# A change to a kernel

A Trainium2 kernel in Tile. Each change is traced through the code before it is run; then its result is given, and at the end why.

## The inputs

From the reference program:

~~~python
D_MODEL = 2048
BATCH = 1
SEQ = 256
DEPTH = 2
GRID_W = 64
CTX_LEN = 256
N_MIXERS = 3
EXPAND = 2
D_BRANCH = EXPAND * D_MODEL
FNET_GROUPS = 16
FNET_GROUP_DIM = D_BRANCH // FNET_GROUPS
ATTN_HEAD_DIM = 64
ATTN_Q_HEADS = D_BRANCH // ATTN_HEAD_DIM
ATTN_KV_HEADS = 8
ATTN_GROUP = ATTN_Q_HEADS // ATTN_KV_HEADS
WINDOW = 128
ATTN_BLOCK = 128
ROPE_BASE = 10000.0
GMLP_CHUNK = 128
GMLP_GROUPS = 16
GMLP_GROUP_DIM = D_BRANCH // GMLP_GROUPS
EPS = 1e-6
NEG_INF = -1e30
kernel_name = 'hybrid_fnet_swa_gmlp_prefix_dit'
_drawn_inputs = setup_inputs
def setup_inputs(seed: int = 0) -> dict:
    key = jax.random.key(seed)
    ks = jax.random.split(key, 18)
    n_of = [len(range(m, DEPTH, N_MIXERS)) for m in range(N_MIXERS)]
    kvw2 = 2 * ATTN_KV_HEADS * ATTN_HEAD_DIM
    def nrm(k, shape, s):
        return jax.random.normal(k, shape, jnp.float32) * s
    return {
        'x': nrm(ks[0], (BATCH, SEQ, D_MODEL), 1.0),
        'c': nrm(ks[1], (BATCH, D_MODEL), 1.0),
        'ctx': nrm(ks[2], (BATCH, CTX_LEN, D_MODEL), 1.0),
        'c_ctx': nrm(ks[3], (D_MODEL,), 1.0),
        'norm_g': 1.0 + nrm(ks[4], (DEPTH, D_MODEL), 0.02),
        'ada_w': nrm(ks[5], (DEPTH, D_MODEL, 3 * D_MODEL), 0.5 * D_MODEL ** -0.5),
        'ada_b': nrm(ks[6], (DEPTH, 3 * D_MODEL), 0.02),
        'w_out': nrm(ks[7], (DEPTH, D_BRANCH, D_MODEL), D_BRANCH ** -0.5),
        'fnet_w_in': nrm(ks[8], (n_of[0], D_MODEL, 2 * D_BRANCH), D_MODEL ** -0.5),
        'fnet_w_mix': nrm(ks[9], (n_of[0], FNET_GROUPS, FNET_GROUP_DIM, FNET_GROUP_DIM), FNET_GROUP_DIM ** -0.5),
        'attn_w_in': nrm(ks[10], (n_of[1], D_MODEL, 2 * D_BRANCH + kvw2), D_MODEL ** -0.5),
        'attn_sink': nrm(ks[11], (n_of[1], ATTN_Q_HEADS), 0.5),
        'gmlp_w_in': nrm(ks[12], (n_of[2], D_MODEL, 3 * D_BRANCH), D_MODEL ** -0.5),
        'gmlp_w_s': nrm(ks[13], (n_of[2], GMLP_GROUPS, GMLP_CHUNK, GMLP_CHUNK), GMLP_CHUNK ** -0.5),
        'gmlp_b_s': 1.0 + nrm(ks[14], (n_of[2], GMLP_GROUPS, GMLP_CHUNK), 0.02),
        'gmlp_ln_g': 1.0 + nrm(ks[15], (n_of[2], D_BRANCH), 0.02),
        'gmlp_ln_b': nrm(ks[16], (n_of[2], D_BRANCH), 0.02),
        'final_g': 1.0 + nrm(ks[17], (D_MODEL,), 0.02),
    }
def setup_inputs(seed=0):
    import zlib
    import numpy as np
    out = dict(_drawn_inputs(seed))
    spreads = {}
    factors = {'ctx': 4.084, 'norm_g': 8.0, 'ada_b': 4.499, 'attn_sink': 8.0, 'final_g': 2.823}
    for name, (base, spread) in spreads.items():
        noise = np.random.default_rng([zlib.crc32(name.encode()), seed]).standard_normal(out[name].shape)
        drawn = base * np.exp(spread * noise) if base else spread * noise
        out[name] = __import__('jax').numpy.asarray(drawn.astype(out[name].dtype))
    for name, factor in factors.items():
        out[name] = (out[name] * factor).astype(out[name].dtype)
    return out
~~~

## The kernel

This version passes the check below. Parts that the changes do not touch are left out, as marked.

~~~python
from contextlib import ExitStack, nullcontext
import numpy as np
import concourse.bass as bass
import concourse.tile as tile
from concourse import mybir
from concourse._compat import with_exitstack
from concourse.masks import make_identity
F32 = mybir.dt.float32
F32R = mybir.dt.float32r
AF = mybir.ActivationFunctionType
ALU = mybir.AluOpType
AX = mybir.AxisListType
P = 128
D = 2048
KT = D // P
DB = 4096
NB = DB // P
N = 256
G = 16
GD = 256
NE = 6
EPS = 1e-6
@with_exitstack
def tile_dit(ctx: ExitStack, tc: tile.TileContext, a: dict, out: bass.AP):
    nc = tc.nc
    V, S, PE, GP = nc.vector, nc.scalar, nc.tensor, nc.gpsimd
    const = ctx.enter_context(tc.tile_pool(name="const", bufs=1))
    rawp = ctx.enter_context(tc.tile_pool(name="raw", bufs=3))
    wsp = ctx.enter_context(tc.tile_pool(name="ws", bufs=6))
    actp = ctx.enter_context(tc.tile_pool(name="act", bufs=20))
    pp = ctx.enter_context(tc.tile_pool(name="ps", bufs=8, space=bass.MemoryType.PSUM))
    dram = ctx.enter_context(tc.tile_pool(name="dram", bufs=1, space=bass.MemoryType.DRAM))
    def psum():
        return pp.tile([P, 512], F32, tag="ps", name="ps")
    def raw(src, q=None):
        t = rawp.tile([P, D], F32, tag="raw", name="raw")
        n = src.shape[-1]
        last_dma[0] = (q or nc.sync).dma_start(t[:, :n], src).ins
        return t
    last_dma = [None]
    def act(dt=F32):
        return actp.tile([P, 512], dt, tag="act", name="act")
    def cload(name, shape, q=None, pool=const):
        t = pool.tile(shape, F32, tag=name, name=name)
        (q or nc.gpsimd).dma_start(t, a[name])
        return t
    def split(h, l, src):
        S.copy(h, src)
        V.tensor_tensor(l, src, h.bitcast(F32), op=ALU.subtract)
    def ws(name, dt=F32):
        return wsp.tile([P, 1024], dt, tag="ws", name=name)
    def half_split(t, i):
        h, l = ws("wh", F32R), ws("wl", F32R)
        cast[0] = S.copy(h, t[:, i * 1024 : (i + 1) * 1024]).ins
        V.tensor_tensor(l, t[:, i * 1024 : (i + 1) * 1024], h.bitcast(F32), op=ALU.subtract)
        return h, l
    cast = [None]
    def ws_split(t):
        return [half_split(t, i) for i in range(2)]
    def mm3(o, wh, wl, xh, xl, start, stop):
        PE.matmul(o, wh, xh, start=start, stop=False)
        PE.matmul(o, wh, xl, start=False, stop=False)
        return PE.matmul(o, wl, xh, start=False, stop=stop).ins
    epsd = const.tile([P, 1], F32, name="epsd")
    GP.memset(epsd, EPS)
    def root(r, v, t, src, bias=None, between=lambda: None):
        first = S.activation(t, src, AF.Sqrt, bias=epsd if bias is None else bias, scale=1.0 / D).ins
        vi = V.tensor_scalar(v, src, 1.0 / D, EPS if bias is None else bias, op0=ALU.mult, op1=ALU.add).ins
        with tc.issue_after(vi):
            between()
        V.reciprocal(r, t)
        V.tensor_tensor(t, r, r, op=ALU.mult)
        V.scalar_tensor_tensor(t, t, -0.5, v, op0=ALU.mult, op1=ALU.mult)
        return first, V.scalar_tensor_tensor(r, t, 1.5, r, op0=ALU.add, op1=ALU.mult).ins
    ident = const.tile([P, P], F32, name="ident")
    make_identity(nc, ident)
    ones = const.tile([P, 1], F32, name="ones")
    GP.memset(ones, 1.0)
    mhalf = const.tile([P, 4], F32, name="mhalf")
    GP.memset(mhalf, -0.5)
    def bcast_rows(r4, dst):
        o = psum()
        for t in range(4):
            PE.matmul(o[:, t * P : (t + 1) * P], r4[:, t : t + 1].broadcast_to([P, P]), ident, start=True, stop=True)
        S.copy(dst, o)
    gs0 = const.tile([P, KT, 2], F32, name="gs0")
    sh0 = const.tile([P, KT, 2], F32, name="sh0")
    gt0 = const.tile([P, KT, 2], F32, name="gt0")
    gs1 = const.tile([P, KT, 2], F32, name="gs1")
    sh1 = const.tile([P, KT, 2], F32, name="sh1")
    gt1 = const.tile([P, KT, 1], F32, name="gt1")
# ... lines 92 to 95 left out
    root_set = const.tile([P, 1], F32, name="root_set")
    S.activation(root_set, epsd, AF.Sqrt)
    sel = const.tile([P, 2], F32, name="sel")
    V.tensor_reduce(sel, ident.rearrange("p (c s) -> p s c", s=32)[:, 0:2, :], axis=AX.X, op=ALU.add)
    def load_uh(g, kh, ld=raw):
        v = ld(a["wu"][g, kh])[:, : 8 * 2 * 127].rearrange("p (k s c) -> p k s c", k=8, s=2)
        m = wsp.tile([P, 8, 127], F32, tag="ws", name="wm")
        V.tensor_tensor(m, v[:, :, 0, :], v[:, :, 1, :], op=ALU.subtract)
        V.tensor_tensor(v[:, :, 0, :], v[:, :, 0, :], v[:, :, 1, :], op=ALU.add)
        return v[:, :, 0, :], m
    def wf(name, dt=F32):
        return wfp.tile([P, 1024], dt, tag="wf", name=name)
    def split_uh(v, m, nms=("m", "p")):
        fl = {}
        for nm, t in [(nm, {"m": m, "p": v}[nm]) for nm in nms]:
            l, h = (wf(f"w{nm}{x}", F32R)[:, : 8 * 127].rearrange("p (k c) -> p k c", k=8) for x in "lh")
            split(h, l, t)
            fl[nm] = (h, l)
        return fl
    def raw_u(src):
        ucnt[0] += 1
        if ucnt[0] % 4:
            return raw(src)
        t = rawu.tile([P, D], F32, tag="rawu", name="rawu")
        nc.sync.dma_start(t[:, : src.shape[-1]], src)
        return t
    ucnt = [0]
    def load_u(g):
        return [split_uh(*f) for f in [load_uh(g, kh, raw_u) for kh in range(2)]]
    lay0 = ctx.enter_context(ExitStack())
    adap = lay0.enter_context(tc.tile_pool(name="ada", bufs=1))
    hxp = lay0.enter_context(tc.tile_pool(name="hx", bufs=14))
    c32 = adap.tile([P, KT, 32], F32, name="c32")
# ... lines 129 to 131 left out
    def hxt(dt=F32):
        return hxp.tile([P, 512], dt, tag="hx", name="hx")
    def h_tile(k):
        return hxt(F32R) if k in outer else act(F32R)
    r_bc = adap.tile([P, 512], F32, name="r_bc")
# ... lines 137 to 140 left out
    sx = sta.enter_context(tc.tile_pool(name="sx", reuse_waits="tile", bufs=1))
    zd = [dram.tile([P, 512], F32, name=f"zd{b}") for b in range(NE)]
    wu0 = []
    with tc.tile_pool(name="st", reuse_waits="tile", bufs=1, side="right") as st, ExitStack() as sts:
        dm = sx.tile([P, 2, N], F32, name="dm")
        ss = st.tile([P, 4, 4], F32, name="ss")
        rr = st.tile([P, 4], F32, name="rr")
        f0 = st.tile([P, KT, 2], F32, name="f0")
        sh16 = st.tile([P, KT, 2], F32, name="sh16")
# ... lines 150 to 152 left out
        def raw_st(src):
            n = ring[0] % ring[1]
            ring[0] += 1
            if n < 3:
                t = rawp.tile([P, D], F32, tag="raw", name="raw")
            elif n < 5:
                t = st.tile([P, D], F32, tag="raw2", name="raw2", bufs=2)
            else:
                t = r3[0].tile([P, D], F32, tag="raw3", name="raw3")
            load(t[:, : src.shape[-1]], src)
            return t
        def load(dst, src):
            with tc.issue_after(last_dma[0]) if last_dma[0] else nullcontext():
                last_dma[0] = nc.sync.dma_start(dst, src).ins
        extp = []
        def ext(dt=F32):
            return extp[0].tile([P, 512], dt, tag="ext", name="ext")
# ... lines 170 to 174 left out
        def ada_load(n):
            i, which, kg = strips[n]
            adat[n] = raw_st(a["awp"][which, i, kg])
        for t in range(4):
            xn.append(sx.tile([P, D], F32, tag="xn", name="xn", bufs=4))
# ... lines 180 to 186 left out
        def pinned():
            return tc.issue_after(pe_end[0]) if pe_end[0] else nullcontext()
        def square(t, n=2, b=0):
            w = 2048 // n
            for c, f in enumerate((S, V)):
                dump = wsp.tile([P, 1024], F32, tag="ws", name="dump")[:, 0:w]
                x = xn[t][:, (b + c) * w : (b + c + 1) * w]
                o = ss[:, t, b + c : b + c + 1]
                if f is S:
                    S.activation(dump, x, AF.Square, accum_out=o)
                else:
                    V.tensor_tensor_reduce(dump, x, x, 1.0, 0.0, ALU.mult, ALU.add, o)
        def norm(s, between=lambda: None, under=lambda: None):
            q = slice(2 * s, 2 * s + 2)
            s2 = st.tile([P, 2], F32, name=f"s2{s}")
            with tc.issue_after(rend[0]) if s else nullcontext():
                V.tensor_reduce(s2, ss[:, q, 0 : 2 if s else 4], axis=AX.X, op=ALU.add)
            v, r, t = (st.tile([P, 2], F32, name=f"r{n}{s}") for n in "vrt")
            chain = root(r, v, t, s2, None, between)[1]
            dh = sx.tile([P, 2, N], F32R, name=f"dh{s}")
            dl = sx.tile([P, 2, N], F32R, name=f"dl{s}")
# ... lines 208 to 217 left out
        def xsplit(t, c):
            h, l = (sx.tile([P, 512], F32R, tag=f"xs{j}", name=f"xs{j}", bufs=4) for j in range(2))
            split(h, l, xn[t][:, c * 512 : (c + 1) * 512])
            xs[t, c] = (h, l)
        def dft(s, c):
            xv = [xs.pop((2 * s + tt, c)) for tt in range(2)]
            dh, dl = dd[s]
            for kp in (2 * c, 2 * c + 1):
                o = psum()
                for kk in range(2):
                    for tt in range(2):
                        q = slice((kp % 2) * N + kk * P, (kp % 2) * N + (kk + 1) * P)
                        pe_end[0] = mm3(o[:, kk * N : (kk + 1) * N], xv[tt][0][:, q], xv[tt][1][:, q], dh[:, tt, :], dl[:, tt, :], tt == 0, tt == 1)
                rawx[kp][s] = act()
                S.copy(rawx[kp][s], o)
        xT = [[None, None] for _ in range(8)]
        def turn_x(s, kps):
            o = {kp: psum() for kp in kps}
            for tt in range(2):
                for kp in kps:
                    for kk in range(2):
                        pe_end[0] = PE.transpose(o[kp][:, kk * N + tt * P : kk * N + (tt + 1) * P], xn[2 * s + tt][:, (2 * kp + kk) * P : (2 * kp + kk + 1) * P], ident).ins
            return o
        def copy_x(s, kp, o):
            xT[kp][s] = hxt() if kp < 4 else act()
            if kp % 2:
                S.copy(xT[kp][s], o)
            else:
                V.tensor_copy(xT[kp][s], o)
        def x_load(kp):
            t = xT[kp][1] = hxt()
            load(t.rearrange("p (k n) -> p k n", k=2), a["xT"][:, 2 * kp : 2 * kp + 2, N : 2 * N])
# ... lines 250 to 264 left out
        def rows_of(which):
            r = st.tile([P, 512], F32, tag="rows", name="rows")
            S.copy(r, oa.pop(which))
            return r
        def turn():
# ... lines 270 to 276 left out
            mod = st.tile([P, 4, 2], F32, tag="mod", name="mod")
# ... lines 278 to 284 left out
        def z_load(i):
            if i:
                t = [wf("wr"), wf("wr"), (ws if i == 2 else wf)("wr")]
            else:
                t = [sx.tile([P, D], F32, tag="xn", name="xn", bufs=4) for _ in range(2)]
                t = [t[0][:, 0:1024], t[0][:, 1024:2048], t[1][:, 0:1024]]
            for j in range(2):
                load(t[j], a["wz0"][i, :, j * 1024 : (j + 1) * 1024])
            load(t[2].rearrange("p (b c) -> p b c", b=NE - 4), a["wz"][0 : NE - 4, :, i * 512 : (i + 1) * 512].rearrange("b p c -> p b c"))
            return t
        def z_split(i, t):
            h, l = ((wf if i % 2 else ws)(n, F32R) for n in ("wh", "wl"))
            split(h, l, t)
            return h, l
        def z_w(i, t, half):
            p = z_split(i, t[half])
            if half == 0:
                q = z_split(i, t[2])
                zb[i] = [tuple(x[:, b * 512 : (b + 1) * 512] for x in q) for b in range(NE - 4)]
            for j in (2 * half, 2 * half + 1):
                zw[4 * i + j] = [
                    *(tuple(t[:, (j % 2) * 512 + b * P : (j % 2) * 512 + (b + 1) * P] for t in p) for b in range(4)),
                    *(tuple(t[:, j * P : (j + 1) * P] for t in q) for q in zb[i]),
                ]
# ... lines 309 to 311 left out
        def z_x(k):
            h, l = (ext(F32R), ext(F32R)) if k else (hxt(F32R), hxt(F32R))
            for s in range(2):
                q = slice(s * N, (s + 1) * N)
                t = xT[k // 2][s][:, (k % 2) * N : (k % 2 + 1) * N]
                V.scalar_tensor_tensor(t, t, gs0[:, k, s : s + 1], r_bc[:, q], op0=ALU.mult, op1=ALU.mult)
                S.activation(h[:, q], t, AF.Identity, bias=sh0[:, k, s : s + 1])
                z_l[k] = V.scalar_tensor_tensor(l[:, q], t, sh0[:, k, s : s + 1], h[:, q].bitcast(F32), op0=ALU.add, op1=ALU.subtract).ins
            zx[k] = (h, l)
        def z_step(k, bs=range(NE)):
            if not zo:
                zo.extend(psum() for _ in range(NE))
            with pinned():
                for b in bs:
                    pe_end[0] = mm3(zo[b], *zw[k][b], *zx[k], k == 0, k == KT - 1)
            if NE - 1 in bs:
                zx.pop(k)
# ... lines 329 to 408 left out
        wfp = us.enter_context(tc.tile_pool(name="wfp", reuse_waits="tile", bufs=8))
        extp.append(sts.enter_context(tc.tile_pool(name="extp", reuse_waits="tile", bufs=10, side="right")))
        r3.append(sts.enter_context(tc.tile_pool(name="raw3", reuse_waits="tile", bufs=1, side="right")))
        ub = us.enter_context(tc.tile_pool(name="ub", reuse_waits="tile", bufs=1))
        ch = ub.tile([P, 4, P], F32R, name="ch")
        cl = ub.tile([P, 4, P], F32R, name="cl")
        ring[:] = 0, 6
        for i in range(4):
            for j in range(4):
# ... lines 418 to 436 left out
                if i == 2 and j == 2:
                    cst = wsp.tile([P, 4, P], F32, tag="ws", name="cst")
# ... lines 439 to 450 left out
    uc = us.enter_context(tc.tile_pool(name="uc", reuse_waits="tile", bufs=2, side="right"))
    mk = cload("mk", [96, G], pool=adap)
    wsr = wsp.tile([P, 512], F32, tag="ws", name="wsr")
# ... lines 454 to 459 left out
    ua = us.enter_context(tc.tile_pool(name="ua", reuse_waits="tile", bufs=2))
    def load_m(g):
        m = uc.tile([P, 2, GD], F32, tag="m", name="m", bufs=1) if g else wsp.tile([P, 2, GD], F32, tag="ws", name="m")
        (nc.scalar if g else nc.gpsimd).dma_start(m, a["wm"][g])
        mt = wsp.tile([P, 2, GD], F32, tag="ws", name="mt")
        lr = uc.tile([P, 2, GD], F32R, tag="ml", name="ml")
        mh = uc.tile([P, 2, GD], F32R, tag="mh", name="mh")
# ... lines 467 to 477 left out
        pqh = ua.tile([P, 512], F32R, tag="pqh", name="pqh")
        pql = ua.tile([P, 512], F32R, tag="pql", name="pql")
        split(pqh, pql, o)
        sp = ua.tile([96, GD], F32R, tag="sp", name="sp")
# ... lines 482 to 485 left out
    fd = [dram.tile([P, 512], F32, name=f"fd{b}") for b in range(NB)]
    rawu = us.enter_context(tc.tile_pool(name="rawu", reuse_waits="tile", bufs=1))
    up = us.enter_context(tc.tile_pool(name="up", reuse_waits="tile", bufs=2))
    asp = up.tile([96, 2, 130], F32R, name="asp", bufs=1)
    for g in range(G):
        w = load_u(g) if g else wu0
        if g == 0:
            am = []
            for i in range(2):
                mh = up.tile([P, 2, P], F32R, name=f"mh{i}", bufs=1)
                ml = up.tile([P, 2, P], F32R, name=f"ml{i}", bufs=1)
# ... lines 497 to 503 left out
        def part(xs, ks=range(KT)):
            for nm, c0, c1 in xs:
                if nm not in oa:
                    oa[nm] = psum()[0:127, 0 : 2 * (c1 - c0)].rearrange("p (s j) -> p s j", s=2)
            for k in ks:
                for nm, c0, c1 in xs:
                    wh, wl = w[k // 8][nm]
                    h, l = hx[k]
                    mm3(oa[nm], wh[:, k % 8, :], wl[:, k % 8, :], h[:, :, c0:c1], l[:, :, c0:c1], k == 0, k == KT - 1)
# ... lines 513 to 517 left out
        if g == 0:
# ... lines 519 to 522 left out
            osl = up.tile([32, 2, 130], F32, name="osl", bufs=1)
            S.copy(osl, o2[32:64])
            osp = up.tile([32, 2, 130], F32, name="osp", bufs=1)
# ... lines 526 to 537 left out
        ph = up.tile([127, 2, 130], F32R, tag="aph", name="aph")
        pl = up.tile([127, 2, 130], F32R, tag="apl", name="apl")
        split(ph, pl, oa["p"])
        def mix(g=g, mh=mh, ml=ml, ph=ph, pl=pl, pqh=pqh, pql=pql, sp=sp):
            for db in range(2):
# ... lines 543 to 551 left out
                gsb = up.tile([P, 2, P], F32, tag="gsb", name="gsb")
                S.copy(gsb, gv)
                ft = up.tile([P, 2, N], F32, tag="ft", name="ft")
# ... lines 555 to 561 left out
    def ada_done(i):
        layer, which, dst = ((0, 2, gt0), (1, 1, gs1), (1, 0, sh1), (1, 2, gt1))[i]
        ns = dst.shape[-1]
        V.tensor_tensor(dst, acc[:, i, 0, :, 0:ns], acc[:, i, 1, :, 0:ns], op=ALU.add)
        V.tensor_tensor(dst, dst, adab[:, layer, which, :, 0:ns], op=ALU.add)
        if (layer, which) == (1, 1):
            V.scalar_tensor_tensor(dst, dst, 1.0, ng[:, 1], op0=ALU.add, op1=ALU.mult)
    def ada_jobs():
        for pieces in ((0,), (1, 2, 3)):
            for kh in range(2):
                cb = adat.tile([P, 2, 1024], F32, tag="cb", name="cb")
# ... lines 573 to 589 left out
    adat = lay0.enter_context(tc.tile_pool(name="adat", bufs=1))
    junk = adat.tile([P, 1024], F32, name="junk")
    acc = adat.tile([P, 4, 2, KT, 2], F32, name="acc")
    with tc.tile_pool(name="yp", reuse_waits="tile", bufs=32) as ypool:
        ys = []
        for b in range(NB):
            y = ypool.tile([P, 512], F32, tag="y", name="y")
# ... lines 597 to 599 left out
        def make_hs(k):
            xt = act()
            hs_end[2] = nc.gpsimd.dma_start(xt, a["xT"][:, k, :]).ins
            h, l = h_tile(k), h_tile(k)
            for s in range(2):
                q = slice(s * N, (s + 1) * N)
                t = xt[:, q]
                V.scalar_tensor_tensor(t, t, gs0[:, k, s : s + 1], r_bc[:, q], op0=ALU.mult, op1=ALU.mult)
                hs_end[1] = S.activation(h[:, q], t, AF.Identity, bias=sh0[:, k, s : s + 1]).ins
                hs_end[0] = V.scalar_tensor_tensor(l[:, q], t, sh0[:, k, s : s + 1], h[:, q].bitcast(F32), op0=ALU.add, op1=ALU.subtract).ins
            hs.append((h, l))
        with tc.tile_pool(name="zp", reuse_waits="tile", bufs=2) as zp:
            def z_out(b, o):
                y = ys[b]
                z = zp.tile([P, 512], F32, tag="z", name="z")
                S.activation(z, o, AF.Silu)
                V.tensor_tensor(y, y, z, op=ALU.mult)
                if b >= NE + 4:
                    with tc.issue_after(hs_end[0]) if b < NE + 8 else nullcontext():
                        for _ in range(2 if b % 4 == 2 else 1):
                            next(ada)
            o4 = [psum() for _ in range(4)]
            for kg in range(4):
                wr = rawp.tile([P, D], F32, tag="raw", name="raw")
# ... lines 624 to 641 left out
            for b in range(NE):
                z = zp.tile([P, 512], F32, tag="z", name="z")
# ... lines 644 to 658 left out
        def y_split0(i):
            for j in range(2):
                h, l = hxt(F32R), hxt(F32R)
                split(h, l, ys[i % 16 * 2 + j])
                yy[i, j] = (h, l)
# ... lines 664 to 686 left out
        for i in range(32):
# ... lines 688 to 700 left out
            if i == 31:
                kv_raw = raw(a["wkv"][0])
                kv_h = wsp.tile([P, 1024], F32R, tag="ws", name="wh")
                kv_l = wsp.tile([P, 1024], F32R, tag="ws", name="wl")
# ... lines 705 to 713 left out
    x1d = dram.tile([2, P, D], F32, name="x1d")
    gated = dram.tile([1, D], F32, name="gated")
    vd = dram.tile([8, 32, 16, 64], F32, name="vd")
    def x1_turn(tb, c):
        o = psum()
        for j in range(4):
            p_end[0] = PE.transpose(o[:, j * P : (j + 1) * P], x1[c * 4 + j][:, tb * P : (tb + 1) * P], ident).ins
        turned.append((tb, c, o))
    def x1_out(tb, c, o, pool=None):
        t = pool.tile([P, 512], F32, tag="xo", name="xo", bufs=4) if pool else act()
        S.copy(t, o)
        nc.scalar.dma_start(x1d[tb, :, c * 512 : (c + 1) * 512], t)
# ... lines 726 to 728 left out
    gr = const.tile([KT, P], F32, name="gr")
# ... lines 730 to 737 left out
        for _ in range(2):
# ... lines 739 to 744 left out
    qr, qv, qt = (const.tile([P, 4], F32, name=f"q{n}") for n in "rvt")
# ... lines 746 to 750 left out
        for _ in range(2):
            x1_out(*turned.pop(0))
    with tc.issue_after(p_end[0]):
        for tb in range(2):
# ... lines 755 to 765 left out
        for tb in range(2):
            x1_turn(tb, 3)
    lay0.close()
    l1c = ctx.enter_context(tc.tile_pool(name="l1c", reuse_waits="tile", bufs=1))
# ... lines 770 to 772 left out
    nsink = l1c.tile([P, 64], F32, name="nsink")
    V.tensor_scalar(nsink, sink, -1.0, None, op0=ALU.mult)
    def roped(dst, src, tb, pool, tag="rt", eng=V):
        t2 = pool.tile([P, 512], F32, tag=tag, name="rt")
        sv = src.rearrange("p (h d) -> p h d", d=64)
        eng.tensor_tensor(dst.rearrange("p (h d) -> p h d", d=64), sv, rope[:, 0, tb, :].unsqueeze(1).broadcast_to([P, 8, 64]), op=ALU.mult)
        s4 = src.rearrange("p (h a t i) -> p h a t i", a=2, t=2, i=16)
        t4 = t2.rearrange("p (h a t i) -> p h a t i", a=2, t=2, i=16)
        sn = rope[:, 1, tb, :].rearrange("p (a t i) -> p a t i", a=2, t=2)
        for t in range(2):
            eng.tensor_tensor(t4[:, :, :, t, :], s4[:, :, :, 1 - t, :], sn[:, :, t, :].unsqueeze(1).broadcast_to([P, 8, 2, 16]), op=ALU.mult)
        eng.tensor_tensor(dst, dst, t2, op=ALU.add)
    with tc.tile_pool(name="h1", reuse_waits="tile", bufs=16) as h1p:
        hx1 = []
        kT = []
        with tc.tile_pool(name="kvp", reuse_waits="tile", bufs=2) as kvp:
            hc1 = []
            for k in range(KT):
                hx = h1p.tile([P, 512], F32R, tag="h1", name="h1")
                hc = kvp.tile([P, 512], F32R, tag="h1c", name="h1c", bufs=16)
                t = kvp.tile([P, 512], F32, tag="ht", name="ht")
# ... lines 794 to 821 left out
            for tb in range(4):
                t = kvp.tile([P, 512], F32, tag="v", name="v", bufs=4)
# ... lines 824 to 826 left out
                t = kvp.tile([P, 512], F32, tag="kr", name="kr", bufs=4)
# ... lines 828 to 841 left out
        oA, curw, kg1, yh = [], [None], [0], []
        with tc.tile_pool(name="ye", reuse_waits="tile", bufs=6) as yep, ExitStack() as ats:
            at = ats.enter_context(tc.tile_pool(name="at", reuse_waits="tile", bufs=2))
# ... lines 845 to 847 left out
            def w1_next():
                n = kg1[0]
                kg1[0] += 1
                if n % 2 == 0:
                    raw1[0] = raw(a["wo1a"][n // 2])
                return half_split(raw1[0], n % 2)
            def y_split(k):
                if k < 6:
                    t = yep.tile([P, 512], F32R, tag='ye', name='ye')
                elif k < 14 or 26 <= k < 28:
                    t = act(F32R)
                else:
                    t = (h1p if k < 26 else fin[0]).tile([P, 512], F32R, tag="h1" if k < 26 else "ys", name="ys", bufs=16 if k < 26 else 6)
                split(t[:, 0:N], t[:, N : 2 * N], y1[k // 2][:, (k % 2) * N : (k % 2 + 1) * N])
                yh.append(t)
            def o1_step(k, os_, wh, wl):
                while len(yh) <= min(k + 2, NB - 1) and (len(yh) < 28 or fin):
                    y_split(len(yh))
                for tb in range(2):
                    mm3(os_[tb], yh[k][:, tb * P : (tb + 1) * P], yh[k][:, N + tb * P : N + (tb + 1) * P], wh, wl, k == 0, k == NB - 1)
            now, posts, rests, turns = [-1], [], [], {}
            def prep_kk(hk):
                kkh = at.tile([P, 512], F32R, tag="kkh", name="kkh")
                kkl = at.tile([P, 512], F32R, tag="kkl", name="kkl")
                b = (hk % 2) * 64
                src = kT[hk // 2][b : b + 64, :]
                with tc.issue_after(kk_hold[0]) if hk < 2 else nullcontext():
                    for c in (0, 64):
                        S.copy(kkh[c : c + 64, :], src)
                for c in (0, 64):
                    (GP if hk else V).tensor_tensor(kkl[c : c + 64, :], src, kkh[b : b + 64, :].bitcast(F32), op=ALU.subtract)
                kk[hk] = (kkh, kkl)
            def finish_q(hk, oq):
                qr = []
                for tb in range(2):
                    t = act()
                    if hk == 0:
                        roped(t, oq[tb], tb, actp, "act")
                    else:
                        t0 = act()
                        S.copy(t0, oq[tb])
                        roped(t, t0, tb, actp, "act", GP)
                    qr.append(t)
                if now[0] < 0:
# ... lines 892 to 898 left out
            def q_turn(p2, qr):
                o = psum()
                for pr in range(2):
                    for tb in range(2):
                        c = (p2 * 2 + pr) * P
                        PE.transpose(o[:, (pr * 2 + tb) * P : (pr * 2 + tb + 1) * P], qr[tb][:, c : c + P], ident)
                return o
            def q_cast(hk, p2, o):
                qa = at.tile([P, 512], F32R, tag="qa", name="qa")
                qb = at.tile([P, 512], F32R, tag="qb", name="qb")
                S.copy(qa[0:64, :], o[0:64, :])
                S.copy(qb[64:128, :], o[64:128, :])
                def low():
                    V.tensor_tensor(qa[64:128, :], o[0:64, :], qa[0:64, :].bitcast(F32), op=ALU.subtract)
                    V.tensor_tensor(qb[0:64, :], o[64:128, :], qb[64:128, :].bitcast(F32), op=ALU.subtract)
                qq[hk, p2] = (qa, qb)
                second(low)
            def units():
# ... lines 917 to 923 left out
                for kind, n in order:
                    if kind == "q":
                        oq = []
                        for kg in range(4):
                            for i in range(2):
                                yield kind, n, kg * 2 + i, oq
                    elif kind == "o":
                        yield kind, n, 0, None
                    else:
# ... lines 933 to 940 left out
            def prep(u):
                kind, n, i, _ = u
                if kind == "o":
                    if i == 1:
                        return None
                    return w1_next()
                src = (kind, n, i // 2)
                if src not in raws1:
                    raws1[src] = raw(a["wq"][n, i // 2] if kind == "q" else a["wz1"][n])
                return half_split(raws1[src], i % 2)
            ready = {}
            def w_cast(n):
                if n >= len(ulist) or n in ready:
                    return
                kind, b, i, _ = ulist[n]
# ... lines 956 to 960 left out
                else:
# ... lines 962 to 964 left out
                    t, i = raws1[src], i % 2
                h = ws("wh", F32R)
                cast[0] = S.copy(h, t[:, i * 1024 : (i + 1) * 1024]).ins
                ready[n] = [h, None, t[:, i * 1024 : (i + 1) * 1024]]
            def w_low(n):
                if n < len(ulist) and ready[n][1] is None:
                    ready[n][1] = ws("wl", F32R)
                    V.tensor_tensor(ready[n][1], ready[n][2], ready[n][0].bitcast(F32), op=ALU.subtract)
            def w_prep(n):
                w_cast(n)
                w_low(n)
            def second(f):
                if now[0] < 0:
                    f()
                else:
                    rests.append((now[0], f))
            def post(f):
                if now[0] < 0:
                    f()
                else:
                    posts.append((now[0] + 1, f))
            def emit_unit():
# ... lines 987 to 993 left out
                if kind == "o":
                    if n == 0 and i == 0:
                        oA.extend([psum(), psum()])
                    for i in range(2):
                        o1_step(n * 2 + i, oA, *(t[:, i * 512 : (i + 1) * 512] for t in w))
                    return
                wh, wl = w
                if kind == "q":
                    if i == 0:
                        o += [psum(), psum()]
                    for j in range(2):
                        k = i * 2 + j
                        q = slice(j * 512, (j + 1) * 512)
                        for tb in range(2):
                            mm3(o[tb], hx1[k][:, tb * P : (tb + 1) * P], hx1[k][:, N + tb * P : N + (tb + 1) * P], wh[:, q], wl[:, q], k == 0, k == KT - 1)
                    if i == 7:
                        post(lambda: finish_q(n, o))
                else:
                    if i == 0:
                        o.append(psum())
                    for k in range(i * 8, i * 8 + 8):
                        q = slice((k % 8) * P, (k % 8 + 1) * P)
                        for part in (0, 1) if k < KT - 1 else (1, 0):
                            if part == 0:
                                PE.matmul(o[0], wh[:, q], hx1[k], start=k == 0, stop=k == KT - 1)
                            else:
                                PE.matmul(o[0][:, 0:N], wl[:, q], hx1[k][:, 0:N], start=False, stop=False)
                    if i == 1:
                        post(lambda: finish_z(n, o[0]))
            def finish_z(n, o):
                if n % 4 == 0:
                    szs[n // 4] = at.tile([P, 4, N], F32, tag="th", name="th", bufs=1)
                th = szs[n // 4][:, n % 4, :]
                zs = at.tile([P, N], F32, tag="zs", name="zs", bufs=3)
                S.copy(zs, o[:, N : 2 * N])
                def total():
                    V.tensor_tensor(zs, o[:, 0:N], zs, op=ALU.add)
                    S.activation(th, zs, AF.Tanh, scale=0.5)
                    rests.append((now[0] + 1, lambda: V.scalar_tensor_tensor(th, th, 1.0, zs, op0=ALU.add, op1=ALU.mult)))
                second(total)
# ... lines 1034 to 1047 left out
            def s_max(i):
                so = hds[i]
                mx = at.tile([P, 2], F32, tag="mx", name="mx")
                for tb in range(2):
                    V.tensor_tensor_reduce(so[tb], so[tb], mask[:, tb, :], -0.125, nsink[:, i : i + 1], ALU.add, ALU.min, mx[:, tb : tb + 1])
                hds[i] = mx, so
            def s_exp(i):
                mx, so = hds[i]
                pt = at.tile([P, 2, 512], F32, tag="p", name="p")
                sm = at.tile([P, 2], F32, tag="sm", name="sm")
                es = at.tile([P, 2], F32, tag="es", name="es")
                for tb in range(2):
                    S.activation(pt[:, tb, :], so[tb], AF.Exp, bias=mx[:, tb : tb + 1], scale=-1.0, accum_out=sm[:, tb : tb + 1])
                S.activation(es, mx, AF.Exp, bias=sink[:, i : i + 1])
                hds[i] = pt, sm, es
            def s_norm(i):
                pt, sm, es = hds.pop(i)
                V.tensor_tensor(sm, sm, es, op=ALU.add)
                V.reciprocal(sm, sm)
                for tb in range(2):
                    S.activation(pt[:, tb, :], pt[:, tb, :], AF.Copy, scale=sm[:, tb : tb + 1])
                pts[i] = pt
            pall = at.tile([P, 2, 16, 4, 2, 32], F32, tag="pall", name="pall", bufs=1)
            vrep = [None]
            def load_v(hk):
                vrep[0] = at.tile([P, 16, 64], F32, tag="vr", name="vr", bufs=1)
                for b in range(4):
                    nc.gpsimd.dma_start(vrep[0][b * 32 : b * 32 + 32], vd[hk])
            def x_turn(i):
                V.transpose(pall[:, i % 2, :, i // 2 % 4].rearrange("p b t i -> p t b i"), pts.pop(i).rearrange("p t (b j) -> p t b j", j=32))
            def stage_o(oo, half):
                for b in range(half * 8, half * 8 + 8):
                    for hh in range(2):
                        for g in range(4):
                            q = slice(g * 32, g * 32 + 32)
                            PE.matmul(oo[g][hh * 64 : hh * 64 + 64, 0:N], vrep[0][q, b, :], pall[q, hh, b].rearrange("p k t i -> p (k t i)"), start=b == 0, stop=b == 15)
            def emit_y(hk, oo):
                th = szs.pop(hk)
                for p2 in range(2):
                    y1.append(act())
                    for g in range(4):
                        dst, z = (x.rearrange("p k (t g i) -> p k t g i", t=2, g=4)[:, :, :, g, :] for x in (y1[-1].rearrange("p (k n) -> p k n", k=2), th[:, p2 * 2 : p2 * 2 + 2]))
                        src = oo[g][:, p2 * P : (p2 + 1) * P].rearrange("p (k t i) -> p k t i", k=2, t=2)
                        V.scalar_tensor_tensor(dst, src, 0.5, z, op0=ALU.mult, op1=ALU.mult)
# ... lines 1092 to 1099 left out
            def run(jobs):
                for p in [p for p in jobs if p[0] <= now[0]]:
                    jobs.remove(p)
                    p[1]()
            early = (16, 24, 32, 40, 48, 56)
            share = (1, 2, 2, 2, 2, 2, 2, 2)
            with tc.manual_schedule(engines=engines):
# ... lines 1107 to 1113 left out
                for i in range(64):
                    now[0], m = i, share[i % 8] + (i > 61 or i == 2)
                    oo = None
                    s_max(i)
# ... lines 1118 to 1127 left out
                    run(rests)
                    if i % 8 == 0 and i:
                        oo = [psum() for _ in range(4)]
                        stage_o(oo, 0)
# ... lines 1132 to 1138 left out
                    if i in early:
                        while len(yh) < 2 * early.index(i) + 2:
                            y_split(len(yh))
                    for _ in range(m - 1):
                        w_low(pos[0] + 2)
# ... lines 1144 to 1155 left out
            with tc.tile_pool(name="fin", reuse_waits="tile", bufs=1) as fp:
                fin.append(fp)
                gbc = fp.tile([P, D], F32, name="gbc")
                nc.gpsimd.dma_start(gbc, gated.broadcast_to([P, D]))
                x2 = []
                for tb in range(2):
                    x2.append([act() for _ in range(4)])
                    for c in range(4):
                        nc.gpsimd.dma_start(x2[tb][c], x1d[tb, :, c * 512 : (c + 1) * 512])
                fg = fp.tile([P, D], F32, name="fg")
                nc.gpsimd.dma_start(fg, a["fg"].broadcast_to([P, D]))
                ss = fp.tile([P, 10], F32, name="ss")
                def evac(tb, cb, o):
                    q, t, x = slice(cb * 512, (cb + 1) * 512), act(), x2[tb][cb]
                    V.tensor_tensor(t, o, gbc[:, q], op=ALU.mult)
                    V.tensor_tensor(x, x, t, op=ALU.add)
                    S.activation(t, x, AF.Square, accum_out=ss[:, tb * 4 + cb : tb * 4 + cb + 1])
                    GP.tensor_tensor(x, x, fg[:, q], op=ALU.mult)
                def part(tb, j, o):
                    q, t, x = slice(1536 + j * 256, 1792 + j * 256), act()[:, 0:256], x2[tb][3][:, j * 256 : (j + 1) * 256]
                    V.tensor_tensor(t, o, gbc[:, q], op=ALU.mult)
                    V.tensor_tensor(x, x, t, op=ALU.add)
                    S.activation(t, x, AF.Square, accum_out=ss[:, 8 + j : 9 + j])
                def known(tb, w, src, b):
                    t = fp.tile([P, 1], F32, tag=f"kn{w}{tb}", name="kn")
                    if w > 1:
                        V.tensor_reduce(t, src, axis=AX.X, op=ALU.add)
                        src = t
                    u = fp.tile([P, 1], F32, tag=f"ku{w}{tb}", name="ku")
                    V.tensor_scalar(u, src, 1.0 / D, b, op0=ALU.mult, op1=ALU.add)
                    return u
                for k in range(28, NB, 2):
                    w = w1_next()
                    for i in range(2):
# ... lines 1190 to 1193 left out
                for kg in range(16):
                    w = ws_split(raw(a["wo1b"][kg]))
                    for j in range(2):
                        k = kg * 2 + j
                        wh, wl = w[j]
                        for tb in range(2):
                            for c in range(2):
                                q = slice(c * 512, (c + 1) * 512)
                                mm3(o[tb][c], yh[k][:, tb * P : (tb + 1) * P], yh[k][:, N + tb * P : N + (tb + 1) * P], wh[:, q], wl[:, q], k == 0, k == NB - 1)
                for tb in range(2):
                    for c in range(2):
                        evac(tb, 1 + c, o[tb][c])
                o = [psum() for _ in range(2)]
                def step(k, tb, wh, wl, q=slice(0, 512)):
                    mm3(o[tb][:, q], yh[k][:, tb * P : (tb + 1) * P], yh[k][:, N + tb * P : N + (tb + 1) * P], wh[:, q], wl[:, q], k == 0, k == (NB - 1, NB - 5)[tb])
                def finish(tb, col, base):
                    r, v, t = (fp.tile([P, 1], F32, name=f"f{n}{tb}") for n in "rvt")
                    root(r, v, t, ss[:, col : col + 1], base)
                    if tb:
                        scale(0, first[0], (0, 1, 3))
                        scale(1, r, (2, 0, 3, 1))
                    else:
                        scale(0, r, (2,))
                        first.append(r)
                first = []
                def scale(tb, r, cs):
                    for c in cs:
                        t = x2[tb][c]
                        if c == 3 and tb:
                            V.scalar_tensor_tensor(t, t, r, fg[:, c * 512 : (c + 1) * 512], op0=ALU.mult, op1=ALU.mult)
                        elif c == 2 or tb and c == 1:
                            V.tensor_scalar(t, t, r, None, op0=ALU.mult)
                        else:
                            S.activation(t, t, AF.Copy, scale=r)
                        (nc.scalar if tb and c == 1 else nc.sync).dma_start(out[tb * P : (tb + 1) * P, c * 512 : (c + 1) * 512], t)
                held = []
                for kg in range(8):
                    t = raw(a["wo1c"][kg])
                    if kg < 5:
                        w = [(h[:, q], l[:, q]) for h, l in ws_split(t) for q in (slice(0, 512), slice(512, 1024))]
                    else:
                        w = []
                        for i in range(2):
                            if kg * 2 + i < 13:
                                for j in range(2):
                                    h, l = act(F32R), act(F32R)
                                    split(h, l, t[:, (i * 2 + j) * 512 : (i * 2 + j + 1) * 512])
                                    w.append((h, l))
                            else:
                                h, l = half_split(t, i)
                                w += [(h[:, q], l[:, q]) for q in (slice(0, 512), slice(512, 1024))]
                    for j in range(4):
                        step(kg * 4 + j, 0, *w[j])
                        if kg < 5:
                            step(kg * 4 + j, 1, *w[j])
                        else:
                            held.append((kg * 4 + j, w[j]))
                evac(0, 3, o[0])
                base = [known(tb, 3, ss[:, tb * 4 : tb * 4 + 3], EPS) for tb in range(2)]
                S.activation(ss[:, 9:10], epsd, AF.Sqrt)
                finish(0, 3, base[0])
                for k, w in held[:-4]:
                    step(k, 1, *w)
                t, x = act(), x2[1][3]
                V.tensor_tensor(t, o[1], gbc[:, 1536:2048], op=ALU.mult)
                V.tensor_tensor(x, x, t, op=ALU.add)
                for j in range(2):
                    oh = psum()[:, 0:256]
                    for i, (k, (wh, wl)) in enumerate(held[-4:]):
                        q = slice(j * 256, (j + 1) * 256)
                        mm3(oh, yh[k][:, P : 2 * P], yh[k][:, N + P : 2 * N], wh[:, q], wl[:, q], i == 0, i == 3)
                    part(1, j, oh)
                    if j == 0:
                        last = known(1, 1, ss[:, 8:9], base[1][:, 0:1])
                finish(1, 9, last)
def _perm():
    j = np.arange(N)
    return np.where(j <= 128, j, 384 - j)
def _tables():
# ... lines 1273 to 1291 left out
    an = (pos[:, :, None] * inv[None, None, :]).astype(f64)
    cs = np.stack([np.cos(an), np.cos(an)], 2).reshape(N, 64)
    sn = np.stack([-np.sin(an), np.sin(an)], 2).reshape(N, 64)
    t["rope"] = np.stack([cs, sn]).reshape(2, 2, P, 64).transpose(2, 0, 1, 3)
    q0, q1 = tok[:P], tok[P:]
    mask = np.zeros((P, 2, 512), f64)
# ... lines 1298 to 1302 left out
def _layout(i):
# ... lines 1304 to 1307 left out
    xp = np.concatenate([x[perm], ctx[perm]], 0)
    m["x2"] = xp
    m["xT"] = ac(xp.T.reshape(KT, P, 512).transpose(1, 0, 2))
    feat = lambda v: v.reshape(v.shape[:-1] + (-1, P))
    m["cc"] = ac(np.stack([i["c"][0].reshape(KT, P), i["c_ctx"].reshape(KT, P)], -1).transpose(1, 0, 2))
    b = i["ada_b"].reshape(2, 3, KT, P).transpose(3, 0, 1, 2)
# ... lines 1314 to 1328 left out
    m["wz0"] = ac(wf[:, DB : DB + 512].reshape(4, 4, P, 512).transpose(0, 2, 1, 3).reshape(4, P, D))
    m["wz"] = ac(wf[:, DB + 512 :].reshape(KT, P, NB - 4, P).transpose(2, 1, 0, 3).reshape(NB - 4, P, D))
    wo = i["w_out"][0]
    m["wo0"] = ac(wo.reshape(16, 2, P, 2, 1024).transpose(3, 0, 2, 1, 4).reshape(2, 16, P, D))
# ... lines 1333 to 1337 left out
    m["wq"] = ac(wa[:, :DB].reshape(4, 4, P, 8, 512).transpose(3, 0, 2, 1, 4).reshape(8, 4, P, D))
    m["wz1"] = ac(wa[:, DB + 1024 :].reshape(KT, P, NB, P).transpose(2, 1, 0, 3).reshape(NB, P, D))
    w1 = i["w_out"][1]
    for nm, c0, kn, cn in (("wo1a", 0, 4, 512), ("wo1b", 512, 2, 1024), ("wo1c", 1536, 4, 512)):
        m[nm] = ac(w1[:, c0 : c0 + cn].reshape(NB // kn, kn, P, cn).transpose(0, 2, 1, 3).reshape(NB // kn, P, D))
    m["sink"] = ac(np.broadcast_to(i["attn_sink"][0], (P, 64)))
    m["fg"] = ac(i["final_g"].reshape(1, D))
    return m
_OUT = (N, D)
def kernel(**inputs):
    import concourse.bacc as bacc
    from concourse.bass_utils import run_bass_kernel_spmd
    inputs = {k: np.asarray(v) for k, v in inputs.items()}
    arrays = _layout(inputs)
    nc = bacc.Bacc("TRN2", target_bir_lowering=False, num_devices=1)
    aps = {k: nc.dram_tensor(f"in_{k}", v.shape, F32, kind="ExternalInput").ap() for k, v in arrays.items()}
    out = nc.dram_tensor("out_0", _OUT, F32, kind="ExternalOutput").ap()
    with tile.TileContext(nc, schedule_with_timeline_sim=True) as tc:
        tile_dit(tc, aps, out)
    r = run_bass_kernel_spmd(nc, [{f"in_{k}": v for k, v in arrays.items()}], core_ids=[0])
    return r.results[0]["out_0"][np.argsort(_perm())][None]
~~~

## The check

Each version is built for the chip and then run in the instruction-level simulator with its race detector on. The run must end, and the outputs must be finite and agree with the reference within bounds. A version can fail by a data race, a semaphore race, a deadlock, NaN or inf, wrong values, a read of memory that it has not written, or a refusal by the build. The simulator fills memory that was never written with NaN and refuses most reads of bytes that still belong to an earlier tile. Tile gives a tile its slot at its first write; tiles of one tag take their slots in the order in which the code first writes them, while other ready work may be reordered; a deadlock over slots is found when the kernel is built.

## Change 1, to the kernel above

~~~diff
--- before.py
+++ after.py
@@ -1165,17 +1165,22 @@
                 fg = fp.tile([P, D], F32, name="fg")
                 nc.gpsimd.dma_start(fg, a["fg"].broadcast_to([P, D]))
                 ss = fp.tile([P, 10], F32, name="ss")
+                def add(x, o, q):
+                    V.tensor_tensor(o, o, gbc[:, q], op=ALU.mult)
+                    V.tensor_tensor(x, x, o, op=ALU.add)
+                def square(x, n):
+                    dump = fp.tile([P, 512], F32, tag="dump", name="dump", bufs=2)
+                    S.activation(dump[:, 0 : x.shape[-1]], x, AF.Square, accum_out=ss[:, n : n + 1])
                 def evac(tb, cb, o):
-                    q, t, x = slice(cb * 512, (cb + 1) * 512), act(), x2[tb][cb]
-                    V.tensor_tensor(t, o, gbc[:, q], op=ALU.mult)
-                    V.tensor_tensor(x, x, t, op=ALU.add)
-                    S.activation(t, x, AF.Square, accum_out=ss[:, tb * 4 + cb : tb * 4 + cb + 1])
-                    GP.tensor_tensor(x, x, fg[:, q], op=ALU.mult)
+                    q, x = slice(cb * 512, (cb + 1) * 512), x2[tb][cb]
+                    add(x, o, q)
+                    square(x, tb * 4 + cb)
+                    if cb < 3:
+                        GP.tensor_tensor(x, x, fg[:, q], op=ALU.mult)
                 def part(tb, j, o):
-                    q, t, x = slice(1536 + j * 256, 1792 + j * 256), act()[:, 0:256], x2[tb][3][:, j * 256 : (j + 1) * 256]
-                    V.tensor_tensor(t, o, gbc[:, q], op=ALU.mult)
-                    V.tensor_tensor(x, x, t, op=ALU.add)
-                    S.activation(t, x, AF.Square, accum_out=ss[:, 8 + j : 9 + j])
+                    x = x2[tb][3][:, j * 256 : (j + 1) * 256]
+                    add(x, o, slice(1536 + j * 256, 1792 + j * 256))
+                    square(x, 8 + j)
                 def known(tb, w, src, b):
                     t = fp.tile([P, 1], F32, tag=f"kn{w}{tb}", name="kn")
                     if w > 1:
@@ -1205,23 +1210,15 @@
                         evac(tb, 1 + c, o[tb][c])
                 o = [psum() for _ in range(2)]
                 def step(k, tb, wh, wl, q=slice(0, 512)):
-                    mm3(o[tb][:, q], yh[k][:, tb * P : (tb + 1) * P], yh[k][:, N + tb * P : N + (tb + 1) * P], wh[:, q], wl[:, q], k == 0, k == (NB - 1, NB - 5)[tb])
+                    return mm3(o[tb][:, q], yh[k][:, tb * P : (tb + 1) * P], yh[k][:, N + tb * P : N + (tb + 1) * P], wh[:, q], wl[:, q], k == 0, k == (NB - 1, NB - 5)[tb])
                 def finish(tb, col, base):
                     r, v, t = (fp.tile([P, 1], F32, name=f"f{n}{tb}") for n in "rvt")
                     root(r, v, t, ss[:, col : col + 1], base)
-                    if tb:
-                        scale(0, first[0], (0, 1, 3))
-                        scale(1, r, (2, 0, 3, 1))
-                    else:
-                        scale(0, r, (2,))
-                        first.append(r)
-                first = []
-                def scale(tb, r, cs):
-                    for c in cs:
+                    for c in (2, 0, 3, 1):
                         t = x2[tb][c]
-                        if c == 3 and tb:
+                        if c == 3:
                             V.scalar_tensor_tensor(t, t, r, fg[:, c * 512 : (c + 1) * 512], op0=ALU.mult, op1=ALU.mult)
-                        elif c == 2 or tb and c == 1:
+                        elif c == 2:
                             V.tensor_scalar(t, t, r, None, op0=ALU.mult)
                         else:
                             S.activation(t, t, AF.Copy, scale=r)
@@ -1236,14 +1233,14 @@
                         for i in range(2):
                             if kg * 2 + i < 13:
                                 for j in range(2):
-                                    h, l = act(F32R), act(F32R)
+                                    h, l = (fp.tile([P, 512], F32R, tag="hw", name="hw", bufs=12) for _ in range(2))
                                     split(h, l, t[:, (i * 2 + j) * 512 : (i * 2 + j + 1) * 512])
                                     w.append((h, l))
                             else:
                                 h, l = half_split(t, i)
                                 w += [(h[:, q], l[:, q]) for q in (slice(0, 512), slice(512, 1024))]
                     for j in range(4):
-                        step(kg * 4 + j, 0, *w[j])
+                        tb0_end = step(kg * 4 + j, 0, *w[j])
                         if kg < 5:
                             step(kg * 4 + j, 1, *w[j])
                         else:
@@ -1252,16 +1249,16 @@
                 base = [known(tb, 3, ss[:, tb * 4 : tb * 4 + 3], EPS) for tb in range(2)]
                 S.activation(ss[:, 9:10], epsd, AF.Sqrt)
                 finish(0, 3, base[0])
-                for k, w in held[:-4]:
-                    step(k, 1, *w)
-                t, x = act(), x2[1][3]
-                V.tensor_tensor(t, o[1], gbc[:, 1536:2048], op=ALU.mult)
-                V.tensor_tensor(x, x, t, op=ALU.add)
+                with tc.issue_after(tb0_end):
+                    for k, w in held[:-4]:
+                        held_end = step(k, 1, *w)
+                add(x2[1][3], o[1], slice(1536, 2048))
                 for j in range(2):
                     oh = psum()[:, 0:256]
-                    for i, (k, (wh, wl)) in enumerate(held[-4:]):
-                        q = slice(j * 256, (j + 1) * 256)
-                        mm3(oh, yh[k][:, P : 2 * P], yh[k][:, N + P : 2 * N], wh[:, q], wl[:, q], i == 0, i == 3)
+                    with tc.issue_after(held_end):
+                        for i, (k, (wh, wl)) in enumerate(held[-4:]):
+                            q = slice(j * 256, (j + 1) * 256)
+                            held_end = mm3(oh, yh[k][:, P : 2 * P], yh[k][:, N + P : 2 * N], wh[:, q], wl[:, q], i == 0, i == 3)
                     part(1, j, oh)
                     if j == 0:
                         last = known(1, 1, ss[:, 8:9], base[1][:, 0:1])
~~~

### Trace

1. The diff in its order.
 - `add(x, o, q)`: two VectorE ops. The first writes PSUM tile `o` in place, the second reads it into `x`.
 - `square(x, n)`: ScalarE Square into tag `dump` of `fp` (bufs=2), accumulating into `ss` column n. The name already exists earlier in `tile_dit`.
 - `evac`: the `act()` scratch goes, and the GpSimd multiply by `fg` runs only for `cb < 3`.
 - `part`: the same helpers on 256 columns.
 - `step` returns the last matmul.
 - `finish`: `first` and `scale` go. Both tb now scale chunks (2, 0, 3, 1), chunk 3 always with `fg`, chunk 1 always on ScalarE.
 - The split weights for kg 5 and for kg 6, i=0, move from `act` to tag `hw` of `fp`, bufs=12.
 - Tail: `tb0_end` and `held_end` with `issue_after` around the TensorE blocks. `add` replaces the temporary for `o[1]`.

2. Is `V.tensor_tensor(o, o, gbc[:, q])` legal? Input 0 is PSUM, input 1 is SBUF. The Trainium skill's PSUM page says a VectorE instruction may take at most one tensor input from PSUM, and that writes need a 4-byte dtype. `psum()` is F32, so both hold. `V.tensor_tensor(x, x, o)` again has one PSUM input. Output and input 0 of the first are the same elements in the same order, so no shifted overlap arises. VectorE does not touch `has_written`, and each later group on a reused bank opens with `start=True` (`k == 0` or `i == 0`).

3. Can TensorE be in the same bank meanwhile? `evac(0, 3, o[0])` runs after the stop at k = 31 for tb 0. The held steps write `o[1]`, a separate tile and so a separate bank. `add(x2[1][3], o[1], ...)` follows the stop at `NB - 5` = 27, the last entry of `held[:-4]`. The two `oh` halves are two `psum()` tiles, each `[:, 0:256]` of its own bank. j=1 matmuls beside j=0's in-place multiply use different banks. Within one bank the tile dependencies order matmul, multiply and add.

4. PSUM slots: `oA` 2, then `o` 4, `o` 2, `oh` 2 is 10 tiles over 8 slots, as in the code before. The only new hold is that a bank lives until the second VectorE op, where it used to end at the first. Those VectorE ops wait on `gbc`, `x2` loads and the matmul, none of which needs a later bank. No cycle comes from it.

5. Are all chunks multiplied by `fg` exactly once? `evac(tb, 1 + c, ...)` covers chunks 1 and 2 and keeps the GpSimd multiply. Chunk 0 belongs to `oA`; its call lies in omitted lines 1190 to 1193, and with `cb` = 0 it also keeps the multiply. For tb 0 chunk 3, `evac(0, 3, o[0])` now skips it and `finish` applies it in `scalar_tensor_tensor(t, t, r, fg[...])`. For tb 1 chunk 3, `part` never had it and `finish` applies it. Once each, on every chunk.

6. Sums of squares. tb 0: columns 0, 1, 2 go to `base[0]`, column 3 to `finish(0, 3, base[0])`. tb 1: columns 4, 5, 6 go to `base[1]`, column 8 to `last`, column 9 to `finish(1, 9, last)`. `square(x, 8 + j)` writes 8 and 9, and `square(x, tb * 4 + cb)` writes the rest. The warm-up Sqrt into column 9 is before `part(1, 1, ...)` in trace order and both run on ScalarE with tile ordering. The square still reads `x` before GpSimd multiplies it, by the WAR dependency. Values are unchanged.

7. tb 1 chunk 3 has three contributions: `x` + `o[1]` (k 0..27) * gbc, then for j = 0 columns 1536..1791 and for j = 1 columns 1792..2047 of k = 28..31. `add(x, o, slice(1536 + j * 256, 1792 + j * 256))` gives a 256-wide `gbc` slice matching `oh`. `dump[:, 0 : x.shape[-1]]` is 256 wide too. Shapes agree.

8. Does rebinding `square` break the early code? The first `square(t, n=2, b=0)` is used in the stage over `xn`, inside the `st` block, executed long before this `def`. Python looks the name up at call time, so only a call deferred past the `def` would see the new one. The deferred lists here (`posts`, `rests`) hold finish_q, finish_z and second's closures, among others, none printed as calling it. `scale` and `first` have no printed user left. `root` has its own local `first`.

9. `hw` slots. `kg * 2 + i < 13` holds for kg 5 (10, 11) and kg 6, i=0 (12): three halves, two j, two tiles each gives 12 tiles. bufs=12, so no `hw` slot is reused and all can stay alive to the held steps. F32R with 512 columns matches `split` and `mm3`.

10. Does the pin cause a slot cycle? The remaining held weights are `half_split` for halves 13, 14, 15: 6 tiles of tag `ws`, whose bufs is 6. Pinned behind `tb0_end` = step(31, 0), the tb 1 uses of half 13 cannot finish before kg 7 is split. Half 13 holds 2 slots and kg 7 takes the other 4, whose earlier owners are weights of kg 4, freed by both tb steps outside the pin. Nothing takes a `ws` tile afterwards. It fits exactly. `raw` tiles are freed by the splits alone.

11. Do the edges themselves form a cycle? Each `issue_after` block traces only matmuls on TensorE, and its target is an earlier TensorE instruction. j=0 follows the last held step, j=1 follows j=0's last matmul. The argument is evaluated on entry, so rebinding `held_end` inside is harmless. `step` and `mm3` return `.ins`, so the type fits. `held[:-4]` has 8 entries, so `held_end` is bound.

12. `act` demand falls: the scratch and 12 weight tiles are gone, leaving x2 (8), the yh tiles and the last y1 tiles. `dump` has two slots, written only by ScalarE and never read, so each frees on completion.

13. Space: `fin` now holds gbc 8, fg 8, ys 6 * 2 = 12, dump 4, hw 24, which is 56 KiB plus some 4-byte-wide tiles padded. The printed `at` tags take kkh, kkl, qa, qb 4 each, th 4, zs 3, p 8, pall 32, vr 4: at least 67 KiB. Could both be open? Printed outer pools are raw 24, ws 24, act 40, h1 32, ye 12, so 132 before const and l1c. With `at` and the old `fin` (28) open together the sum would be 227 KiB, above about 208, so the passing build must have closed `ats` (in omitted lines 1144 to 1155). With it closed, `fin` fits in the room `at` had: 132 + 56 = 188 plus const and l1c, which already fitted beside 67.

14. `finish(0, ...)` now issues all four scales and stores at once. Chunk 0 and 1 on ScalarE wait for GpSimd's `fg` multiply; chunk 2 and 3 run on VectorE. `scale=r` is a [P, 1] operand, legal as before. Stores cover columns c * 512 of rows tb * 128, all eight blocks once. tb 1 chunk 1 on ScalarE is then stored from the scalar queue behind a tile dependency. `r` for tb 0 has its own tile name `fr0`, never overwritten by tb 1.

15. Weighing: no fault found. The riskiest new access is the in-place multiply in PSUM, closed by the single PSUM input, F32, and separate tiles in `psum()`. Next is the pinned tail with exactly 6 `ws` and 12 `hw` tiles, closed by counts that equal the bufs. Some doubt stays on omitted lines and on space. The forecast is a pass.

Verdict before the run: it passes the check (chance of passing: 90 in 100).

### Result

The version passed the check. It also gave the right result on a Trainium2 chip.

## Why change 1 passed

A near version deadlocked:

~~~text
DeadlockException: Deadlock detected!
Tile act_16640 (needed by I-16642, InstTensorCopy from kernel.py::48) is waiting for a slot of tag 'act' (without tag= or offset=, a tile's tag is its name) of pool 'act' (bufs=20); all of that tag's slots are held by act_15609, act_15618, act_15789, act_15790, act_15791, act_15792, act_15797, act_15798, act_15799, act_15800, act_16606, act_16607, act_16610, act_16611, act_16614, act_16615, act_16618, act_16619, act_16636, act_16637.
If the tiles on a line above must be live at the same time, raise bufs= for their tag or give some of them another tag.
  line 1352, in kernel: with tile.TileContext(nc, schedule_with_timeline_sim=True) as tc:
~~~

From that version to this one:

~~~diff
--- before.py
+++ after.py
@@ -1170,5 +1170,5 @@
                     V.tensor_tensor(x, x, o, op=ALU.add)
                 def square(x, n):
-                    dump = act()
+                    dump = fp.tile([P, 512], F32, tag="dump", name="dump", bufs=2)
                     S.activation(dump[:, 0 : x.shape[-1]], x, AF.Square, accum_out=ss[:, n : n + 1])
                 def evac(tb, cb, o):
@@ -1234,5 +1234,5 @@
                             if kg * 2 + i < 13:
                                 for j in range(2):
-                                    h, l = act(F32R), act(F32R)
+                                    h, l = (fp.tile([P, 512], F32R, tag="hw", name="hw", bufs=12) for _ in range(2))
                                     split(h, l, t[:, (i * 2 + j) * 512 : (i * 2 + j + 1) * 512])
                                     w.append((h, l))
~~~

The riskiest place is the tail. `with tc.issue_after(tb0_end)` puts each held `step(k, 1, *w)` behind tb 0's last step, so every split weight from kg 5 on must stay live until k = 31 of tb 0 is issued. The condition `kg * 2 + i < 13` gives three halves, two j and two tiles each: 12 tiles. `tag="hw", bufs=12` gives one slot per tile. The other halves, 13 to 15, take 6 `ws` tiles of 6.

The near version drew the 12 from `act`. Its message lists 20 holders, which the code likely explains as 8 `x2` tiles, 2 `yh` tiles (k = 26 and 27) and 10 weight tiles, five pairs. The waiting act_16640, needed by an `InstTensorCopy`, fits the `S.copy` of the sixth pair. Its slot could come only from a pair whose tb 1 use is pinned behind tb 0 steps that need that pair: a cycle. The deciding rule, that a live tile keeps its slot and a tag has only `bufs` slots, comes from the message; the pin comes from the code. The `dump` line also differs, but no holder needs it as an explanation.

In the kernel before the change the 12 tiles also came from `act`, but the held steps carried no pin, so tb 1 work could be taken earlier and free slots.

The trace in hindsight. The forecast was right. Steps 9 and 10 decided it: 12 `hw` tiles for 12 slots and 6 `ws` tiles for 6, with the pin counted as keeping them live. Step 12 noted that `act` demand falls but did not see that the pin would have deadlocked the old tag. Step 5 (the call for chunk 0), step 8 (deferred calls) and step 13 (that `ats` was closed) rested partly on left-out lines. The pass settles that the build found room and no slot cycle, and that the values hold. The right result on the chip settles that the in-place PSUM multiply works there in this kernel.

To carry over. When an `issue_after` pin delays the last readers of split weights, count every tile that must stay live until the pinned instruction, and compare the total with the `bufs` of its tag together with that tag's other live tiles.
